# A change to a kernel

A Trainium2 kernel in Tile. Each change is traced through the code before it is run; then its result is given, and at the end why.

## The inputs

From the reference program:

~~~python
D_MODEL = 1024
BATCH = 1
SEQ = 256
DEPTH = 2
CHUNK = 64
Q_BLOCK = 128
HEAD_DIM = 64
FOX_HEADS = 8
FOX_DIM = FOX_HEADS * HEAD_DIM
GLA_HEADS = 4
GLA_DK = 64
GLA_DV = 128
GLA_QK = GLA_HEADS * GLA_DK
GLA_V = GLA_HEADS * GLA_DV
GLA_RANK = 16
GLA_TAU = 16.0
MIX_WIDTH = FOX_DIM + GLA_V
IN_COLS = 3 * FOX_DIM + FOX_HEADS + 2 * GLA_QK + 2 * GLA_V + GLA_RANK
S5_GROUP = 16
S5_GROUPS = D_MODEL // S5_GROUP
S5_STATE = 64
D_FF = 2816
N_EXPERTS = 8
TOP_K = 2
EXPERT_FF = 2816
N_EVEN = (DEPTH + 1) // 2
N_ODD = DEPTH // 2
EPS = 1e-6
DEPTH_2 = 1
CTX_LEN = 256
GRID_W = 64
N_MOD = 6
DA_HEADS = 8
DA_QK = 64
DA_V = 2 * DA_QK
DA_QK_COLS = DA_HEADS * 2 * DA_QK
DA_WIDTH = DA_HEADS * DA_V
ROPE_THETA = 10000.0
ROPE_FREQS = DA_QK // 4
RW_HEADS = 16
RW_HEAD = 64
RW_WIDTH = RW_HEADS * RW_HEAD
RW_W_LORA = 64
RW_A_LORA = 64
RW_G_LORA = 128
RW_SHIFT_CH = 3 * RW_WIDTH + RW_W_LORA + RW_A_LORA + RW_G_LORA
RW_LN_EPS = 64e-5
L2_EPS = 1e-12
N_BRANCH = 2
PEER_HEADS = 8
def setup_inputs(seed=0):
    out = dict(first_inputs(seed))
    for name, value in second_inputs(seed + 1).items():
        if name != "x":
            out[name + "_2"] = value
    return out
def setup_inputs(seed=0):
    import zlib
    import numpy as np
    out = dict(_drawn_inputs(seed))
    spreads = {}
    factors = {'e_gla_b2': 7.483,
     'e_gla_norm': 3.203,
     'o_norm_mix': 4.398,
     'o_mod_mix_b': 3.004,
     'o_lam_re': 64.0,
     'o_b_re': 2.898,
     'o_c_im': 2.9,
     'b_mod_2': 2.897,
     'norm1_g_2': 4.469,
     'q_norm_g_2': 8.0,
     'k_norm_g_2': 8.0,
     'diff_out_g_2': 39.144,
     'rw_w_up_2': 22.558,
     'rw_a_up_2': 4.417,
     'rw_ln_g_2': 55.464,
     'rw_ln_b_2': 64.0,
     'norm2_g_2': 23.744,
     'diff_lambda_2': 2.7,
     'rw_k_a_2': 2.767}
    for name, (base, spread) in spreads.items():
        noise = np.random.default_rng([zlib.crc32(name.encode()), seed]).standard_normal(out[name].shape)
        drawn = base * np.exp(spread * noise) if base else spread * noise
        out[name] = jnp.asarray(drawn.astype(out[name].dtype))
    for name, factor in factors.items():
        out[name] = (out[name] * factor).astype(out[name].dtype)
    return out
~~~

## The kernel

This version passes the check below. Parts that the changes do not touch are left out, as marked.

~~~python
import math
from contextlib import ExitStack
import numpy as np
import concourse.bass as bass
import concourse.tile as tile
from concourse import mybir
F32, F32R = mybir.dt.float32, mybir.dt.float32r
U32 = mybir.dt.uint32
I32 = mybir.dt.int32
AF = mybir.ActivationFunctionType
OP = mybir.AluOpType
AX = mybir.AxisListType
PSUM, DRAM = bass.MemoryType.PSUM, bass.MemoryType.DRAM
T = 256
# ... lines 15 to 33 left out
assert all((n > 64) == (s0 < NPAIR) for _, s0, n in PARTS)
TURN = [(r, g) for a, b in ((0, 5), (0, 6)) for i in range(3) for r, g in ((b, 2 * i), (b, 2 * i + 1), (a, i + 3 * (b - 5)))]
CX = 4
EARLY = -1
# ... lines 38 to 43 stand in the diff
    return np.ascontiguousarray(v.reshape(-1, 128).T)
def xlay(x):
    return np.ascontiguousarray(x.T.reshape(-1, 128, x.shape[0]).transpose(1, 0, 2))
def wlay(w, g=256):
    k, n = w.shape
    return np.ascontiguousarray(w.reshape(k // 128, 128, n // g, g).transpose(2, 1, 0, 3))
def host(inp):
    g = {k: np.asarray(v) for k, v in inp.items()}
    A = {}
    pv = {}
    A["x"] = xlay(g["x"][0])
    eye = np.eye(128, dtype=np.float32)
    A["ident"] = eye
    s = np.arange(128)
    A["cmask"] = np.where(s[None, :] <= s[:, None], 0.0, NEG).astype(np.float32)
    oh = np.zeros((128, 8 * 128), np.float32)
# ... lines 60 to 63 left out
    for i, L in enumerate((64, 32, 16, 8, 4, 2, 1)):
# ... lines 65 to 73 left out
    pv["c2"] = cols(g["c_2"])
    pv["cctx"] = cols(g["c_ctx_2"])
    for n in ("e_norm_mix", "e_norm_ffn", "o_norm_mix", "o_norm_ffn", "final_norm", "norm1_g_2", "norm2_g_2"):
        pv[n] = cols(g[n])
    w = g["e_w_in"][0]
    fq, fk, fv, ff, gq, gk, gv, gg, glr = np.split(w, np.cumsum([512, 512, 512, 8, 256, 256, 512, 512]), axis=1)
    small = np.zeros((1024, 64), np.float32)
# ... lines 81 to 84 left out
    fb = np.zeros((128, 1), np.float32)
# ... lines 86 to 105 left out
        return np.repeat(v.reshape(8, 8, 64), 16, axis=1).transpose(1, 0, 2)
# ... lines 107 to 110 left out
    pv["par16"] = np.stack([(s // 16) % 2 == 0, (s // 16) % 2 == 1], axis=1).astype(np.float32)
    pv["par64"] = np.stack([s < 64, s >= 64], axis=1).astype(np.float32)
    pv["grp16"] = (s[:, None] // 16 == np.arange(8)[None, :]).astype(np.float32)
    pv["router"] = g["o_router"][0].reshape(8, 128, 8).transpose(1, 0, 2).reshape(128, 64)
    pv["iota8"] = np.tile(np.arange(8, dtype=np.float32), (128, 1))
    A["m_gu"] = np.stack([np.concatenate([wlay(g["o_exp_gate"][0][e], 128), wlay(g["o_exp_up"][0][e], 128)], axis=3) for e in range(8)])
    A["m_dn"] = g["o_exp_down"][0].reshape(8, 11, 2, 128, 1024).transpose(0, 1, 3, 2, 4)
    pv["caps"] = np.tile(np.array([32 * u for u in UNITS], np.float32), (128, 1))
    pv["offs"] = np.tile(np.array([OFFS[r] for r in range(8)], np.float32), (128, 1))
    pv["tiebrk"] = np.tile(7.0 - np.arange(8, dtype=np.float32), (128, 1))
    pv["rowslot"] = np.stack([s0 + s % n for _, s0, n in PARTS], axis=1).astype(np.float32)
    A["iotas"] = np.tile(np.arange(NSLOT, dtype=np.float32), (128, 1))
    A["before"] = (s[:, None] < s[None, :]).astype(np.float32)
# ... lines 124 to 127 left out
    dl = np.zeros((128, 4), np.float32)
# ... lines 129 to 131 left out
    bd = (s[:, None] // 64 == s[None, :] // 64).astype(np.float32)
# ... lines 133 to 135 left out
    pm = np.zeros((128, 128), np.float32)
# ... lines 137 to 143 left out
    inv = (np.float32(10000.0) ** (-np.arange(16, dtype=np.float32) / np.float32(16))).astype(np.float32)
    row = (tt // 64).astype(np.float32)
    col = (tt % 64).astype(np.float32)
    axis = ch // 32
    ang = np.where(axis[:, None] == 0, row[None, :], col[None, :]).astype(np.float32) * inv[ch % 16][:, None]
    A["rope"] = np.stack([np.cos(ang), np.sin(ang)], axis=1).astype(np.float32)
# ... lines 150 to 152 left out
    lo = np.concatenate([g["rw_w_up_2"][0], g["rw_a_up_2"][0]], axis=1).transpose(1, 0, 2).reshape(128, 2, 8, 128)
    A["lora"] = np.concatenate([lo, g["rw_g_up_2"][0].reshape(128, 1, 8, 128)], axis=1).transpose(2, 0, 1, 3)
    for n in ("rw_k_k", "rw_k_a", "rw_ln_g", "rw_ln_b"):
        pv[n] = cols(g[n + "_2"])
    pv["r_k"] = cols(g["rw_r_k_2"])
    c64 = np.arange(64)
    st = (c64[:, None] < c64[None, :]).astype(np.float32)
    inc = (c64[:, None] <= c64[None, :]).astype(np.float32)
# ... lines 161 to 167 stand in the diff
    A["w_bb"] = wlay(g["w_branch_b_2"][0])
    A["w_out"] = wlay(g["w_out_2"][0])
    A["wq"] = wlay(g["peer_wq_2"][0])
    A["keys"] = g["peer_keys_2"][0].transpose(3, 0, 1, 2)
    A["iota128"] = np.tile(np.arange(128, dtype=np.float32), (128, 1))
# ... lines 173 to 175 left out
    for n, v in pv.items():
        off[n] = (o, v.shape[1])
        o += v.shape[1]
        parts.append(v)
    A["pv"] = np.concatenate(parts, axis=1)
    return {k: np.ascontiguousarray(v) for k, v in A.items()}, off
class Pair:
    def __init__(self, hi, lo):
        self.hi, self.lo = hi, lo
    def __getitem__(self, i):
        return Pair(self.hi[i], self.lo[i])
class Slots:
    def __init__(self, parts, cols=slice(None)):
        self.parts, self.cols = parts, cols
        self.each = parts[0].hi.shape[1]
    def __getitem__(self, i):
        if isinstance(i[1], slice):
# ... lines 193 to 195 left out
class Ring:
    def __init__(self, pairs):
        self.pairs, self.i = pairs, 0
    def next(self, shape):
        self.i += 1
        p = self.pairs[self.i % len(self.pairs)]
        return Pair(*(t.rearrange("p (a b) -> p a b", b=shape[-1]) for t in (p.hi, p.lo)))
class K:
    def __init__(self, ctx, tc, A, off, out, stop=None):
        self.ctx, self.tc, self.nc, self.A, self.off, self.out, self.stop = ctx, tc, tc.nc, A, off, out, stop
        self.P = ctx.enter_context(tc.tile_pool(name="persist", bufs=1))
        self.bank = "b"
# ... lines 208 to 210 left out
    def psum(self, name="b", bank=None):
        self.n += 1
        return self.ps[bank or self.bank].tile([128, 512], F32, tag="b", name=f"{name}{self.n}")
    def banks(self, c, **n):
        self.ps = {b: c.enter_context(self.tc.tile_pool(name=f"psum_{b}{self.n}", bufs=k, space=PSUM)) for b, k in n.items()}
        self.bank = next(iter(n))
        self.nt = c.enter_context(self.tc.tile_pool(name=f"norm{self.n}", bufs=1, side="right"))
    def wslot(self, src, shape=(128, 8, 256)):
        self.n += 1
        t = self.W.tile([128, 2048], F32, tag="w", name=f"w{self.n}")
        size = int(np.prod(shape[1:]))
        v = t[:, :size]
        if len(shape) == 3:
            v = v.rearrange("p (a b) -> p a b", a=shape[1])
        self.nc.sync.dma_start(v, src)
        return v
    def const(self, name, shape, dt=F32):
        t = self.P.tile(list(shape), dt, name="c_" + name)
        self.nc.sync.dma_start(t, self.A[name])
        return t
    def pvec(self, name, i=None):
        o, n = self.off[name]
        return self.pv[:, o:o + n] if i is None else self.pv[:, o + i:o + i + 1]
    def setup(self):
        nc, P = self.nc, self.P
        self.pv = self.const("pv", [128, sum(n for _, n in self.off.values())])
        self.x = self.P.tile([128, KT, T], F32, name="xT")
        nc.sync.dma_start(self.x, self.A["x"])
        self.ident = self.const("ident", [128, 128])
        self.ones_d = P.tile([128, 128], F32, name="ones_d")
        nc.vector.memset(self.ones_d, 1.0 / D)
        self.ones = P.tile([128, T], F32, name="ones")
# ... lines 243 to 248 left out
    def conds(self, p):
# ... lines 250 to 255 left out
        self.c2 = p.tile([128, KT, 32], F32, name="c2")
# ... lines 257 to 283 left out
        b, self.bank = self.bank, "m"
        self.mods(g0, g1)
        self.bank = b
    def modscale(self, norm, scale, name):
        t = self.P.tile([128, KT], F32, tag="modscale", name=name, bufs=2)
        self.nc.vector.scalar_tensor_tensor(t, scale, 1.0, self.pvec(norm), op0=OP.add, op1=OP.mult)
        return t
    def rstd(self, ps, n=T, scale=1.0, eps=None, name="rs"):
# ... lines 292 to 301 left out
        ps = self.psum("ms")
# ... lines 303 to 307 left out
    def norm(self, x, scale, shift, out, r=None):
# ... lines 309 to 339 left out
    def pair(self, p, shape, name, tags=(None, None), **kw):
# ... lines 341 to 354 left out
    def wT(self, ps, w, h, kt=KT):
# ... lines 356 to 358 left out
        ps = [self.psum(name, b) for b in (self.bank if len(self.bank) == 2 else 2 * self.bank)]
# ... lines 360 to 371 left out
    def wpair(self, src, eng=None):
        _, a, b = src.shape
# ... lines 374 to 397 left out
    def layer0_mix(self, outer):
        nc, tc, A = self.nc, self.tc, self.A
        mod = self.mod
        r = self.stats(self.x)
        with tc.tile_pool(name="modsfirst", bufs=MF) as self.Wm0:
# ... lines 403 to 405 left out
        with ExitStack() as c:
# ... lines 407 to 431 left out
            la = p.tile([128, 2, T], F32, name="la")
# ... lines 433 to 529 left out
    def gla(self, p, tp, gq, gk, gv, gg, b, lmask, mix):
# ... lines 531 to 534 left out
        def diag(lv, lhs, rhs):
            for o in range(2):
                ps = self.psum("gl")
                r = slice(64 * o, 64 * o + 64)
                for half in range(2):
                    sl = slice(128 * half, 128 * half + 128)
                    for m in range(2):
                        c0 = 128 * (2 * half + m)
# ... lines 543 to 545 left out
        for lv, L in enumerate((128, 64, 32, 16, 8, 4, 2, 1)):
            f = tp.tile([128, 2, T], F32, tag="f", name=f"f{L}")
            nb = T // (2 * L)
# ... lines 549 to 590 left out
        nc, tc, A, mod = self.nc, self.tc, self.A, self.mod
# ... lines 592 to 619 left out
        ps = self.psum("gu")
        for j in range(2):
            self.wT(ps[:, 256 * j:256 * j + 256], ws[:, :, 128 * j:128 * j + 128], h)
        t = tp.tile([128, T], F32, tag="sg", name=f"sg{self.n}")
        nc.scalar.activation(t, ps[:, :256], AF.Silu)
        nc.vector.tensor_mul(out, ps[:, 256:512], t)
    def s5_a(self, p, lr, li, dt, n, name):
# ... lines 627 to 630 left out
        mag, co, si, fr, fi, t0, t1, t2 = (tl(i) for i in ("mag", "cos", "sin", "fr", "fi", "t0", "t1", "t2"))
# ... lines 632 to 635 left out
        v.tensor_scalar(t1, t1, 12582912.0, None, op0=OP.subtract)
# ... lines 637 to 641 left out
        nc.scalar.activation(co, t1, AF.Sin, bias=self.halfpi)
# ... lines 643 to 665 left out
    def s5_tables(self, p):
        nc, tc, A = self.nc, self.tc, self.A
# ... lines 668 to 676 left out
        with tc.tile_pool(name="s5pre", bufs=1) as q:
            dte = q.tile([128, 8], F32, name="dte")
            nc.scalar.activation(dte, self.pvec("s5_dtc"), AF.Exp)
            for hf in range(2):
# ... lines 681 to 687 left out
                mag, co, si, fr, fi, t0, t1 = self.s5_a(q, lam[:, 0], lam[:, 1], dtc.rearrange("p t s -> p (t s)"), 256, "ch")
# ... lines 689 to 699 left out
        with tc.tile_pool(name="s5pre2", bufs=1) as q:
# ... lines 701 to 706 left out
            mag, co, si, fr, fi, t0, t1 = self.s5_a(q, self.pvec("s5_lr"), self.pvec("s5_li"), dte, 32, "st")
# ... lines 708 to 743 left out
            pw = q.tile([128, 7, 2, 32], F32, name="pw")
# ... lines 745 to 756 left out
    def layer1_mix(self):
        nc, tc, A, mod = self.nc, self.tc, self.A, self.mod
        v = nc.vector
        sc = self.modscale("o_norm_mix", mod[:, 56:64], "sc2")
        with ExitStack() as c:
# ... lines 762 to 823 left out
            for s in range(4):
                ws = self.wpair(A["s5_glu"][s])
                for m in range(2):
                    ps = self.psum("glu")
                    self.wT(ps[:, :T], ws[:, :, 128 * m:128 * m + 128], yh)
                    sg = tp.tile([128, T], F32, tag="sgm", name=f"sgm{s}{m}")
# ... lines 830 to 834 left out
    def route_begin(self):
        nc, v, mod = self.nc, self.nc.vector, self.mod
        sc = self.moe_sc = self.modscale("o_norm_ffn", mod[:, 80:88], "sc3")
        rt = self.pvec("router").rearrange("p (k e) -> p k e", k=8)
        rw = self.P.tile([128, KT, 8], F32, name="rw")
        v.tensor_mul(rw, rt, sc.rearrange("p (k o) -> p k o", o=1).to_broadcast([128, KT, 8]))
        ps = self.psum("rc")
# ... lines 842 to 845 left out
        ps = self.psum("lg")
# ... lines 847 to 871 left out
        ps, xt, rc = self.routed
# ... lines 873 to 887 left out
        both = q.tile([128, 2, 8], F32, name="both")
# ... lines 889 to 905 left out
        v.tensor_tensor(w8, row(key), col(key), op=OP.is_gt)
        v.tensor_reduce(rank, w8, axis=AX.X, op=OP.add)
        v.tensor_tensor(w8, row(rank), col(io), op=OP.is_equal)
# ... lines 909 to 913 left out
        v.tensor_tensor(w9, row(io), col(rank), op=OP.is_equal)
# ... lines 915 to 944 left out
        nc, tc, A, mod = self.nc, self.tc, self.A, self.mod
# ... lines 946 to 960 left out
                    self.before = q.tile([128, 128], F32, name="before")
# ... lines 962 to 1004 left out
    turn = 0
    def experts(self, wp, tp, hp, xs, xp, tb, order, acc):
        nc, A = self.nc, self.A
# ... lines 1008 to 1070 left out
        for r, g0 in TURN:
# ... lines 1072 to 1087 left out
            for (_, s0, n), ya in zip(parts, live[r]):
                nt = min(128 // n, nf)
                for f0 in range(0, nf, nt):
# ... lines 1091 to 1105 left out
                    sg = tp.tile([128, 128], F32, tag="sg", name=f"msg{self.n}")
# ... lines 1107 to 1120 left out
        for _ in tail:
            pass
    def moe_general(self, sc, gates, acc):
        nc, tc, A = self.nc, self.tc, self.A
        v = nc.vector
        v.memset(acc, 0.0)
        with tc.tile_pool(name="mgenh", bufs=1) as p:
# ... lines 1128 to 1130 left out
        nc, tc, A = self.nc, self.tc, self.A
# ... lines 1132 to 1159 left out
        def tile(name, dt=F32):
            return self.nt.tile([128, T], dt, tag="sq", name=name, bufs=4)
# ... lines 1162 to 1165 left out
        ps = self.psum("ms")
# ... lines 1167 to 1188 left out
    def layer2_mix(self):
        nc, tc, A, mod = self.nc, self.tc, self.A, self.mod
        m2 = mod[:, 96:144]
        with ExitStack() as c:
# ... lines 1193 to 1201 left out
            with ExitStack() as c2:
# ... lines 1203 to 1256 left out
                def gates(i):
                    for t in GATES.get(i, ()):
                        ps = self.psum("gz", "k")
                        self.wT(ps[:, :T], self.w2(50 + t), h2[:, :, T:])
                        sg = self.rt.tile([128, T], F32, tag="sg", name=f"gz{t}", bufs=1)
# ... lines 1262 to 1275 left out
        nc, tc, A = self.nc, self.tc, self.A
        v_ = nc.vector
# ... lines 1278 to 1289 left out
        ps = self.psum("lam")
# ... lines 1291 to 1296 left out
        v_ = nc.vector
        tp = self.dt
        u = self.n
        ps = self.psum("qk")
# ... lines 1301 to 1313 left out
    def diff_head(self, hd, h2, oa):
        nc, A = self.nc, self.A
        v_ = nc.vector
        tp = self.dt
# ... lines 1318 to 1323 left out
        ps = self.psum("v")
        self.wT(ps, self.w2(16 + hd), h2)
        vc = tp.tile([128, 512], F32, tag="e0", name=f"dvc{hd}")
        nc.scalar.copy(vc, ps)
        ps = self.psum("v")
        for i in range(4):
            nc.tensor.transpose(ps[:, 128 * i:128 * i + 128], vc[:, 128 * i:128 * i + 128], self.ident)
        vt = tp.tile([128, 4, 128], F32, tag="v", name=f"dv{hd}")
        nc.scalar.copy(vt, ps.rearrange("p (i c) -> p i c", i=4))
        pTs = []
        for qt in range(2):
            st = tp.tile([128, 8], F32, tag="st", name=f"dst{hd}{qt}", bufs=2)
            es = []
            for m in range(2):
                r = slice(64 * m, 64 * m + 64)
# ... lines 1339 to 1342 left out
                nc.scalar.activation(e, ps, AF.Exp, bias=st[:, m:m + 1], accum_out=st[:, 2 + m:3 + m])
# ... lines 1344 to 1349 left out
            for kt in range(4):
                nc.tensor.transpose(pt[:, 128 * kt:128 * kt + 128], es[0][:, 128 * kt:128 * kt + 128], self.ident)
            pT = tp.tile([128, 512], F32, tag="pT", name=f"dpT{hd}{qt}", bufs=2)
            nc.scalar.copy(pT, pt)
            pTs.append(pT)
        po = self.psum("o")
        for qt, pT in enumerate(pTs):
# ... lines 1357 to 1361 left out
        nc.tensor.matmul(pn[:, :T], self.ones[:, :128], sq[:, :T], start=True, stop=True)
        r = self.rstd(pn[:, :T], scale=1.0 / 128)
# ... lines 1364 to 1366 left out
    def shift(self, ps, j, out):
# ... lines 1368 to 1370 left out
        nc.scalar.activation(out, ps, AF.Copy, scale=w[1])
        nc.vector.scalar_tensor_tensor(out[:, :, 1:], ps[:, :, :T - 1], w[0], out[:, :, 1:], op0=OP.mult, op1=OP.add)
        nc.vector.scalar_tensor_tensor(out[:, :, :T - 1], ps[:, :, 1:], w[2], out[:, :, :T - 1], op0=OP.mult, op1=OP.add)
    def rwkv_setup(self, c, h2):
        nc, tc, A = self.nc, self.tc, self.A
        v_ = nc.vector
        p = self.rp = c.enter_context(tc.tile_pool(name="rw", bufs=1))
        self.rt = c.enter_context(tc.tile_pool(name="rwt", bufs=2))
        def cst(name, shape):
            t = p.tile(shape, F32, name="r_" + name)
            nc.sync.dma_start(t, A[name])
            return t
# ... lines 1383 to 1389 stand in the diff
        v_.memset(self.lneps[:, 1:2], 1e-12)
        self.ka1 = p.tile([128, 8], F32, name="ka1")
        v_.tensor_scalar(self.ka1, self.pvec("rw_k_a"), -1.0, 1.0, op0=OP.mult, op1=OP.add)
        self.hb = p.tile([128, 32], F32, name="hb")
        o = self.off["w0"][0]
        v_.tensor_scalar(self.hb, self.pv[:, o:o + 32], 0.5, None, op0=OP.mult)
        self.pad = [p.tile([128, 16, 64], F32, name=f"pad{i}") for i in range(2)]
# ... lines 1397 to 1402 stand in the diff
        self.shift(ps.rearrange("p (s t) -> p s t", s=2), 24, self.lw)
        nc.scalar.activation(self.lw[0:64], self.lw[0:64], AF.Tanh)
        self.sgd = p.tile([128, 1, T], F32, name="sgd")
        ps = self.psum("gd")
        self.wT(ps[:, :T], self.w2(49), h2[:, :, T:])
        self.shift(ps[:, None, :T], 25, self.sgd)
        nc.scalar.activation(self.sgd, self.sgd, AF.Tanh, scale=0.5)
        v_.tensor_scalar(self.sgd, self.sgd, 0.5, 0.5, op0=OP.mult, op1=OP.add)
    def rw_scores(self, i, h2):
        nc, A = self.nc, self.A
        v_ = nc.vector
        g_ = nc.gpsimd
        p, tp = self.rp, self.rt
        lora = p.tile([128, 3, 128], F32, tag="lora", name=f"lora{i}", bufs=2)
        nc.sync.dma_start(lora, A["lora"][i])
        def proj(name, j, n):
            out = p.tile([128, n // T, T], F32, tag=name, name=f"{name}{i}", bufs=2 if name == "v" else 1)
            ps = self.psum(name, "k")
# ... lines 1421 to 1449 stand in the diff
        r = proj("r", i, T)
        kk = p.tile([128, 2, T], F32, tag="kk", name=f"kk{i}")
        sq = tp.tile([128, 2, T], F32, tag="sq", name=f"ksq{i}", bufs=1)
        v_.tensor_scalar(kk, k, self.pvec("rw_k_k", i), None, op0=OP.mult)
        nc.scalar.activation(sq, kk, AF.Square)
        ps = self.psum("kn")
# ... lines 1456 to 1509 stand in the diff
        ps = self.psum("bo")
        nc.tensor.matmul(ps[:, :T], self.bd, sq[:, 0], start=True, stop=True)
        bg = p.tile([128, 2, T], F32, tag="bg", name=f"bg{i}", bufs=2)
        v_.tensor_mul(bg[:, 0], v[:, 1], ps[:, :T])
        ps = self.psum("gu")
        nc.tensor.matmul(ps[:, :T], lora[:, 2], self.sgd[:, 0], start=True, stop=True)
        nc.scalar.copy(bg[:, 1], ps[:, :T])
        return v, AL, MA, MR, BKt, WC, bg
    def rw_chain(self, i, st, TT, ob):
        nc = self.nc
        v_ = nc.vector
        g_ = nc.gpsimd
        p, tp = self.rp, self.rt
        v, AL, MA, MR, BKt, WC, bg = st
        hb = slice(64 * (i % 2), 64 * (i % 2) + 64)
        y = p.tile([128, 2, T], F32, tag="y", name=f"y{i}")
        S = None
        for c in range(8):
            n = f"{i}_{c}"
            s, cc = divmod(c, 4)
            UV = tp.tile([128, 2, 128], F32, tag="UV", name="UV" + n)
            g_.memset(UV[0:64], 0.0)
            ps = self.psum("vt")
            for d in range(2):
                nc.tensor.transpose(ps[:64, 128 * d:128 * d + 128], v[:, s, 64 * (3 - cc if d else cc):64 * (3 - cc if d else cc) + 64], self.ident)
            nc.scalar.copy(UV[64:128], ps[:64, :256].rearrange("p (d x) -> p d x", d=2))
            R = tp.tile([128, 2, 2, 64], F32, tag="R", name="R" + n)
# ... lines 1537 to 1558 stand in the diff
                        nc.tensor.matmul(ps[rr, 64 * d:64 * d + 64], UV[:, d, rr], MR[:, d, o, cc], start=False, stop=d == o == 1, skip_group_check=True)
                nc.scalar.copy(y[:, :, 64 * cc:64 * cc + 64], ps[:, :128].rearrange("p (d t) -> p d t", d=2))
                if cc == 3:
# ... lines 1562 to 1571 stand in the diff
                v_.tensor_add(Sn, pv, S)
                v_.tensor_mul(Sn, Sn, wc)
            S = Sn
        yt = y
        v_.tensor_add(yt[:, 0], y[:, 0], y[:, 1, ::-1])
        ps = self.psum("mu")
# ... lines 1578 to 1580 left out
        ps = self.psum("var")
        nc.tensor.matmul(ps[:, :T], self.bd, yt[:, 1], start=True, stop=True)
        rs = self.rstd(ps[:, :T], eps=self.lneps[:, 0:1], scale=1.0 / 64)
        v_.tensor_mul(yt[:, 0], yt[:, 0], rs)
        v_.tensor_scalar(yt[:, 0], yt[:, 0], self.pvec("rw_ln_g", i), self.pvec("rw_ln_b", i), op0=OP.mult, op1=OP.add)
        g_.tensor_add(yt[:, 0], yt[:, 0], bg[:, 0])
# ... lines 1587 to 1589 left out
        else:
            nc.sync.dma_start(ob[:, i], yt[:, 1])
    def rw_inverse(self, i, M):
# ... lines 1593 to 1599 stand in the diff
        ps = self.psum("ga")
        for t in range(16):
            for b in range(4):
                nc.tensor.matmul(ps[32 * b:32 * b + 32, 16 * t:16 * t + 16], A[:, :, 16 * b + t], self.ident[:64, 16 * b:16 * b + 16], start=True, stop=True)
# ... lines 1604 to 1607 left out
        for t in range(1, 16):
            v_.tensor_mul(pr[:, :t, :t], G[:, t:t + 1, :t].to_broadcast([128, t, t]), X[:, :t, :t].rearrange("p u s -> p s u"))
            v_.tensor_reduce(X[:, t, :t], pr[:, :t, :t], axis=AX.X, op=OP.add, negate=True)
        for b in range(4):
            rr = slice(32 * b, 32 * b + 32)
            v_.tensor_copy(self.pad[0][rr, :, 16 * b:16 * b + 16], X[rr])
            nc.gpsimd.tensor_copy(self.pad[1][rr, :, 16 * b:16 * b + 16], X[rr].rearrange("p t s -> p s t"))
        hb = 64 * (i % 2)
        half = [slice(hb, hb + 32), slice(hb + 32, hb + 64)]
        hb = slice(hb, hb + 64)
        if i < 2:
            self.TT = self.TT if i else p.tile([128, 32, 64], F32, name="TT")
        TT = self.TT
        Tv = TT[hb].rearrange("p i (b t) -> p t b i", b=4)
        for g in range(4):
            ps = self.psum("tb")
            for t in range(4):
                nc.tensor.transpose(ps[:64, 128 * t:128 * t + 128], self.pad[0][:, 4 * g + t], self.ident)
            e = nc.scalar.copy if g % 2 else v_.tensor_copy
            e(Tv[:, 4 * g:4 * g + 4], ps[:64].rearrange("p (t b i) -> p t b i", t=4, b=4))
        ps = self.psum("tc")
# ... lines 1629 to 1634 left out
        pv = ps[:64].rearrange("p (t i) -> p i t", t=16)
        nc.scalar.activation(T0, pv, AF.Copy, scale=ev[:64])
        v_.tensor_scalar(T2[:, :, 16:32], pv[:32], od[:32], None, op0=OP.mult)
        ps = self.psum("p1")
        for a in range(32):
            for h in range(2):
                rr = slice(32 * h, 32 * h + 32)
                nc.tensor.matmul(ps[rr, 16 * a:16 * a + 16], A[rr, a, rr], T0[rr, a], start=True, stop=True)
        nc.scalar.activation(P1[hb], ps[:64].rearrange("p (i t) -> p i t", i=32), AF.Copy, scale=od[:64])
        p2 = self.psum("p2")
        for a in range(32):
            nc.tensor.matmul(p2[:32, 16 * a:16 * a + 16], TT[half[0], a, 0:32], P1[half[0], a], start=True, stop=True)
        v_.tensor_sub(T2[:, :, 0:16], T0[0:32], p2[:32].rearrange("p (i t) -> p i t", i=32))
        ps = self.psum("p3")
        for a in range(32):
            for h in range(2):
                nc.tensor.matmul(ps[32 * h:32 * h + 16, 16 * a:16 * a + 16], P1[half[h], a], TT[half[h], a, 32 * h + 16:32 * h + 32], start=True, stop=True)
        for h in range(2):
            nc.scalar.activation(TT[half[h], :, 32 * h + 16:32 * h + 32][0:16], ps[32 * h:32 * h + 16].rearrange("p (i t) -> p i t", i=32), AF.Copy, scale=-1.0)
        for g in range(2):
            sl = slice(16 * g, 16 * g + 16)
            ps = self.psum("p4")
            for a in range(16):
                nc.tensor.matmul(ps[32:64, 32 * a:32 * a + 32], A[0:32, 16 * g + a, 32:64], T2[:, 16 * g + a], start=True, stop=True)
            (nc.scalar.copy if g else v_.tensor_copy)(P2[half[1], sl], ps[32:64].rearrange("p (i t) -> p i t", i=16))
            ps = self.psum("p5")
# ... lines 1661 to 1667 stand in the diff
        tp = c.enter_context(tc.tile_pool(name="mgt", bufs=MB))
        ma = c.enter_context(tc.tile_pool(name="mgd", bufs=1, space=DRAM)).tile([128, KT, T], F32, name="ma")
        def load(src, k, name):
            t = tp.tile([128, T], F32, tag="t", name=f"{name}{k}")
            nc.sync.dma_start(t, src[:, k])
            return t
        def sigmoid(i):
            t = load(sz, i, "sg")
# ... lines 1676 to 1683 stand in the diff
        sums = self.rp.tile([128, 2, T], F32, tag="kk", name="sums")
        self.r2 = self.late.tile([128, T], F32, name="r2")
        chain()
# ... lines 1687 to 1690 left out
        for b, wo in enumerate((A["w_ba"], A["w_bb"])):
            for s in range(4):
                self.bank = "d" if b == 0 else ("a", "d", "ki")[s % 3]
                ws = self.wpair(wo[s], nc.gpsimd if b == 0 else None)
                for i, ps in enumerate(self.wT2("br", ws, h2[:, :, T * b:T * b + T]), 2 * s):
                    sg = sigmoid(KT * b + i)
                    v.tensor_mul(sg, ps[:, :T], sg)
                    if b == 0:
                        nc.sync.dma_start(ma[:, i], sg)
                    else:
                        v.tensor_add(sg, sg, load(ma, i, "ma"))
                        self.split(sg, h2[:, i, :T])
        for s in range(4):
            self.bank = ("d", "ki", "a")[s % 3]
            for i, ps in enumerate(self.wT2("res", self.wpair(A["w_out"][s]), h2[:, :, :T]), 2 * s):
# ... lines 1706 to 1711 left out
        ps = self.psum("ms", "k")
        for j in range(2):
            nc.tensor.matmul(ps[:, :T], self.ones_d, sums[:, j], start=j == 0, stop=j == 1)
        nc.scalar.activation(self.r2, ps[:, :T], AF.Sqrt, bias=self.eps)
        v.reciprocal(self.r2, self.r2)
    def peer(self):
        nc, tc, A, mod = self.nc, self.tc, self.A, self.mod
        v_ = nc.vector
# ... lines 1720 to 1722 left out
        with ExitStack() as c:
# ... lines 1724 to 1737 left out
            with ExitStack() as c2:
                self.W = c2.enter_context(tc.tile_pool(name="weights4", bufs=4))
                self.Wh = c2.enter_context(tc.tile_pool(name="weights4h", bufs=8))
                for hd in self.peer_route(c2, h, idx, iota, xd):
# ... lines 1742 to 1749 left out
            with ExitStack() as c2:
# ... lines 1751 to 1799 left out
            xr = act[:, 0:KT]
# ... lines 1801 to 1804 left out
    def peer_route(self, c, h, idx, iota, xd):
        nc, tc, A = self.nc, self.tc, self.A
        v_ = nc.vector
        p = c.enter_context(tc.tile_pool(name="pr", bufs=1))
        tp = c.enter_context(tc.tile_pool(name="prt", bufs=2))
        keys = p.tile([128, 8, 2, 128], F32, name="keys")
        iota16 = iota[:, :16]
        R = p.tile([128, 2, 3, 128], F32, name="routed")
# ... lines 1813 to 1854 left out
        self.bank = "r"
# ... lines 1856 to 1867 left out
        v_ = self.nc.vector
# ... lines 1869 to 1876 left out
    def run(self):
# ... lines 1878 to 1906 left out
        with tc.tile_pool(name="late", bufs=1) as self.late:
# ... lines 1908 to 1911 left out
def body(tc, A, off, out, stop=None):
# ... lines 1913 to 1919 left out
    A = {n: nc.dram_tensor(n, a.shape, mybir.dt.from_np(a.dtype), kind="ExternalInput").ap() for n, a in arrays.items()}
# ... lines 1921 to 1926 left out
~~~

## The check

Each version is built for the chip and then run in the instruction-level simulator with its race detector on. The run must end, and the outputs must be finite and agree with the reference within bounds. A version can fail by a data race, a semaphore race, a deadlock, NaN or inf, wrong values, a read of memory that it has not written, or a refusal by the build. The simulator fills memory that was never written with NaN and refuses most reads of bytes that still belong to an earlier tile. Tile gives a tile its slot at its first write; tiles of one tag take their slots in the order in which the code first writes them, while other ready work may be reordered; a deadlock over slots is found when the kernel is built. The race detector takes semaphore waits and drains, with what follows from them, as order. Queue order serves between TensorE's matmuls and transposes, except in the row-tile case below; on another engine it does not order a compute instruction's write after an earlier compute instruction's read, whatever the distance. It also counts as data races, when nothing orders them, two engines on one PSUM bank and 32-partition quadrant, reads included; two matmuls from different row tiles of one tiling mode into one bank and quadrant; and two Pool instructions in which different Q7 cores both read or both write the same 16 partitions, the cores being counted from each operand's start partition. A wait on an engine's compute instruction covers its earlier compute instructions. Most reads of SBUF or PSUM bytes last written under another tensor's name are refused, padding included.

## Change 1, to the kernel above

~~~diff
--- before.py
+++ after.py
@@ -38,6 +38,7 @@
 GATES = {0: (0, 1), 1: (2, 3), 2: (4, 5), 3: (6, 7), 4: (8, 9), 5: (10, 11), 6: (12, 13, 14, 15)}
 WB, MB = 5, 6
 MF = 8
+ELB, BKB = 1, 2
 TURN += [(r, g) for r in (1, 2, 3, 4, 7) for g in range(6)]
 def cols(v):
     v = np.asarray(v, np.float32).reshape(-1)
@@ -161,7 +162,7 @@
     wm = np.concatenate([st, inc], axis=1)
     A["wmask"] = np.stack([np.concatenate([wm, wm]), np.concatenate([wm, wm[::-1]])], axis=1)
     A["eye32"] = np.tile(np.eye(32, dtype=np.float32), (4, 1))
-    sm = np.ones((128, 2 * T), np.float32)
+    sm = np.ones((128, T), np.float32)
     sm[:, 0::64] = 0.0
     A["smask"] = sm
     A["w_ba"] = wlay(g["w_branch_a_2"][0])
@@ -1383,7 +1384,7 @@
         self.wmask = cst("wmask", [128, 2, 128])
         self.eye32 = cst("eye32", [128, 32])
         xr = self.x.rearrange("p k t -> p (k t)")
-        self.smask = xr[:, 1536:]
+        self.smask = xr[:, 1536:1536 + T]
         nc.sync.dma_start(self.smask, A["smask"])
         self.lneps = p.tile([128, 2], F32, name="lneps")
         v_.memset(self.lneps[:, 0:1], 64e-5)
@@ -1397,6 +1398,7 @@
         self.apart = xr[:, :1536].rearrange("p (c o t) -> p c o t", c=12, o=2)
         for t in self.pad + [self.apart]:
             nc.gpsimd.memset(t, 0.0)
+        self.room = {}
         self.lw = p.tile([128, 2, T], F32, name="lw")
         ps = self.psum("lw")
         self.wT(ps, self.w2(48), h2)
@@ -1421,29 +1423,33 @@
             self.wT(ps[:, :n], self.w2(24 + j), h2 if n > T else h2[:, :, T:])
             self.shift(ps[:, :n].rearrange("p (s t) -> p s t", t=T), j, out)
             return out
-        lw = self.lw.rearrange("p s t -> p (s t)")
+        lw = self.lw
         c0 = math.exp(-0.5)
-        def decays(d):
+        if i < 2:
+            room = {n: p.tile([128] + list(w), F32, tag=f"{n}{i}", name=f"{n}{i}") for n, w in
+                    dict(AL=(3, 2, 4, 64), MA=(2, 2, 2, 4, 64), MR=(2, 2, 4, 64), BKt=(14, 128), WC=(2, 2, 2, 4)).items()}
+            g_.memset(room["WC"], 0.0)
+            self.room[i] = room
+        AL, MA, MR, BKt, WC = (self.room[i % 2][n] for n in ("AL", "MA", "MR", "BKt", "WC"))
+        def decays(s, d):
             pw, pa = self.psum("lo"), self.psum("la")
-            nc.tensor.matmul(pw, lora[0:64, d], lw[0:64], start=True, stop=True)
-            nc.tensor.matmul(pa, lora[64:128, d], lw[64:128], start=True, stop=True)
-            t = tp.tile([128, 7, T], F32, tag="el", name=f"el{i}_{d}", bufs=1)
-            sg, a, Pi = (t[:, 2 * m:2 * m + 2].rearrange("p s t -> p (s t)") for m in range(3))
-            E3 = t[:, 6]
-            nc.scalar.activation(sg, pw, AF.Tanh, bias=self.hb[:, 8 * d + i:8 * d + i + 1], scale=0.5)
-            nc.scalar.activation(a, pa, AF.Tanh, bias=self.hb[:, 16 + 8 * d + i:17 + 8 * d + i], scale=0.5)
-            v_.tensor_scalar(t[:, 0:4], t[:, 0:4], 0.5, 0.5, op0=OP.mult, op1=OP.add)
-            if d == 0:
-                v_.tensor_tensor_scan(Pi, self.smask, sg, 0.0, op0=OP.mult, op1=OP.add)
-            else:
-                v_.tensor_tensor_scan(Pi[:, ::-1], self.smask, sg[:, ::-1], 0.0, op0=OP.mult, op1=OP.add)
+            nc.tensor.matmul(pw[:, :T], lora[0:64, d], lw[0:64, s], start=True, stop=True)
+            nc.tensor.matmul(pa[:, :T], lora[64:128, d], lw[64:128, s], start=True, stop=True)
+            t = tp.tile([128, 4, T], F32, tag="el", name=f"el{i}_{s}{d}", bufs=ELB)
+            sg, a, Pi, E3 = (t[:, m] for m in range(4))
+            nc.scalar.activation(sg, pw[:, :T], AF.Tanh, bias=self.hb[:, 8 * d + i:8 * d + i + 1], scale=0.5)
+            nc.scalar.activation(a, pa[:, :T], AF.Tanh, bias=self.hb[:, 16 + 8 * d + i:17 + 8 * d + i], scale=0.5)
+            v_.tensor_scalar(t[:, 0:2], t[:, 0:2], 0.5, 0.5, op0=OP.mult, op1=OP.add)
+            turn = slice(None, None, -1) if d else slice(None)
+            v_.tensor_tensor_scan(Pi[:, turn], self.smask, sg[:, turn], 0.0, op0=OP.mult, op1=OP.add)
             v_.tensor_sub(sg, Pi, sg)
             nc.scalar.activation(sg, sg, AF.Exp, scale=-c0)
-            nc.scalar.activation(E3, Pi[:, T:], AF.Exp, scale=-c0)
-            ends = Pi.rearrange("p (s c t) -> p s c t", s=2, t=64)
+            if s:
+                nc.scalar.activation(E3, Pi, AF.Exp, scale=-c0)
+            ends = Pi.rearrange("p (c t) -> p c t", t=64)
             for o in range(2):
                 rr = slice(64 * o, 64 * o + 64)
-                nc.scalar.activation(WC[rr, d, o].rearrange("p (s c) -> p s c", s=2), (ends[:, :, ::-1, 0] if d else ends[:, :, :, 63])[rr], AF.Exp, scale=-c0)
+                nc.scalar.activation(WC[rr, s, d, o], (ends[:, ::-1, 0] if d else ends[:, :, 63])[rr], AF.Exp, scale=-c0)
             nc.scalar.activation(Pi, Pi, AF.Exp, scale=c0)
             return sg, a, Pi, E3
         k = proj("k", 8 + i, 512)
@@ -1456,54 +1462,46 @@
         nc.tensor.matmul(ps, self.bd, sq.rearrange("p j t -> p (j t)"), start=True, stop=True)
         rs = self.rstd(ps, 512, eps=self.lneps[:, 1:2])
         v_.tensor_mul(kk, kk, rs.rearrange("p (j t) -> p j t", j=2))
-        AL = p.tile([128, 2, 12, 64], F32, tag="AL", name=f"AL{i}", bufs=2)
-        MA = p.tile([128, 2, 2, 8, 64], F32, tag="MA", name=f"MA{i}", bufs=2)
-        MR = p.tile([128, 2, 2, 4, 64], F32, tag="MR", name=f"MR{i}", bufs=2)
-        BKt = p.tile([128, 2, 7, 128], F32, tag="BKt", name=f"BKt{i}", bufs=2)
-        WC = p.tile([128, 2, 2, 8], F32, tag="WC", name=f"WC{i}", bufs=2)
-        g_.memset(WC, 0.0)
-        for d in range(2):
-            n = f"{i}_{d}"
-            E1, a, E2, E3 = decays(d)
-            t1 = E1
-            def fl(x, s=None):
-                x = x.rearrange("p (s t) -> p s t", t=T) if len(x.shape) == 2 else x
-                if d:
-                    x = x[:, :, ::-1]
-                if s is None:
-                    return x.rearrange("p s (c t) -> p s c t", t=64)
-                return x[:, s].rearrange("p (c t) -> p c t", t=64)
-            BK = tp.tile([128, 8, 2, 64], F32, tag="BK", name="BK" + n, bufs=1)
-            BK5 = BK.rearrange("p (s c) a t -> p s c a t", s=2)
-            ap = self.apart
+        for s, d in ((0, 0), (0, 1), (1, 0), (1, 1)):
+            n = f"{i}_{s}{d}"
+            E1, a, E2, E3 = decays(s, d)
+            def fl(x):
+                return (x[:, ::-1] if d else x).rearrange("p (c t) -> p c t", t=64)
+            BK = tp.tile([128, 4, 2, 64], F32, tag="BK", name="BK" + n, bufs=BKB)
+            ap = self.apart[:, 4:12] if s else self.apart[:, 8 * d:8 * d + 4]
             for o in range(2):
                 rr = slice(64 * o, 64 * o + 64)
-                v_.tensor_mul(ap[rr, :8, o].rearrange("p (s c) t -> p s c t", s=2), fl(kk)[rr], fl(E1)[rr])
-                v_.tensor_mul(ap[rr, 8:, o], fl(r, 0)[rr], fl(E3[:, None], 0)[rr])
-                g_.tensor_copy(AL[rr, d], ap[rr, :, o])
-            g_.tensor_mul(t1, kk.rearrange("p s t -> p (s t)"), a)
-            v_.tensor_mul(BK5[:, :, :, 0], fl(t1), fl(E2))
+                v_.tensor_mul(ap[rr, 0:4, o], fl(kk[:, s])[rr], fl(E1)[rr])
+                if s:
+                    v_.tensor_mul(ap[rr, 4:8, o], fl(r[:, 0])[rr], fl(E3)[rr])
+                    g_.tensor_copy(AL[rr, 1:3, d], ap[rr, :, o].rearrange("p (m c) t -> p m c t", m=2))
+                else:
+                    g_.tensor_copy(AL[rr, 0, d], ap[rr, :, o])
+            g_.tensor_mul(E1, kk[:, s], a)
+            v_.tensor_mul(BK[:, :, 0], fl(E1), fl(E2))
             v_.tensor_scalar(a, a, self.pvec("rw_k_a", i), self.ka1[:, i:i + 1], op0=OP.mult, op1=OP.add)
-            g_.tensor_mul(a, a, k.rearrange("p s t -> p (s t)"))
-            v_.tensor_mul(BK5[:, :, ::-1, 1] if d else BK5[:, :, :, 1], *(x.rearrange("p (s c t) -> p s c t", s=2, t=64) for x in (a, E2)))
-            ps = self.psum("mc")
-            for c in range(4):
-                nc.tensor.matmul(ps[:, 128 * c:128 * c + 128], BK[:, c].rearrange("p a t -> p (a t)"), self.apart[:, c].rearrange("p o t -> p (o t)"), start=True, stop=True)
-            v_.tensor_mul(MA[:, d, :, 0:4].rearrange("p o c t -> p c o t"), ps.rearrange("p (c o t) -> p c o t", c=4, o=2),
-                          self.wmask[:, d, None, None, 0:64].to_broadcast([128, 4, 2, 64]))
-            zz = self.apart.rearrange("p (m c) o t -> p m c (o t)", m=3)
-            for c2 in range(2):
+            g_.tensor_mul(a, a, k[:, s])
+            v_.tensor_mul(BK[:, ::-1, 1] if d else BK[:, :, 1], *(x.rearrange("p (c t) -> p c t", t=64) for x in (a, E2)))
+            if s == 0:
                 ps = self.psum("mc")
-                for c in range(2):
-                    nc.tensor.matmul(ps[:, 256 * c:256 * c + 256], BK[:, 4 + 2 * c2 + c].rearrange("p a t -> p (a t)"), zz[:, 1:3, 2 * c2 + c], start=True, stop=True)
-                pv = ps.rearrange("p (c m o t) -> p m c o t", c=2, m=2, o=2)
-                for m, dst in enumerate((MA[:, d, :, 4 + 2 * c2:6 + 2 * c2], MR[:, d, :, 2 * c2:2 * c2 + 2])):
-                    v_.tensor_mul(dst.rearrange("p o c t -> p c o t"), pv[:, m], self.wmask[:, d, None, None, 64 * m:64 * m + 64].to_broadcast([128, 2, 2, 64]))
-            for s in range(2):
-                ps = self.psum("bt")
-                for c in range(4 - s):
-                    nc.tensor.transpose(ps[:, 128 * c:128 * c + 128], BK[:, 4 * s + c].rearrange("p a s -> p (a s)"), self.ident)
-                nc.scalar.copy(BKt[:, d, 4 * s:4 * s + 4 - s], ps.rearrange("p (c t) -> p c t", c=4)[:, :4 - s])
+                for c in range(4):
+                    nc.tensor.matmul(ps[:, 128 * c:128 * c + 128], BK[:, c].rearrange("p a t -> p (a t)"), ap[:, c].rearrange("p o t -> p (o t)"), start=True, stop=True)
+                v_.tensor_mul(MA[:, 0, d].rearrange("p o c t -> p c o t"), ps.rearrange("p (c o t) -> p c o t", c=4, o=2),
+                              self.wmask[:, d, None, None, 0:64].to_broadcast([128, 4, 2, 64]))
+            else:
+                zz = ap.rearrange("p (m c) o t -> p m c (o t)", m=2)
+                for c2 in range(2):
+                    ps = self.psum("mc")
+                    for c in range(2):
+                        nc.tensor.matmul(ps[:, 256 * c:256 * c + 256], BK[:, 2 * c2 + c].rearrange("p a t -> p (a t)"), zz[:, :, 2 * c2 + c], start=True, stop=True)
+                    pv = ps.rearrange("p (c m o t) -> p m c o t", c=2, m=2, o=2)
+                    for m, dst in enumerate((MA[:, 1, d, :, 2 * c2:2 * c2 + 2], MR[:, d, :, 2 * c2:2 * c2 + 2])):
+                        v_.tensor_mul(dst.rearrange("p o c t -> p c o t"), pv[:, m], self.wmask[:, d, None, None, 64 * m:64 * m + 64].to_broadcast([128, 2, 2, 64]))
+            ps = self.psum("bt")
+            for c in range(4 - s):
+                nc.tensor.transpose(ps[:, 128 * c:128 * c + 128], BK[:, c].rearrange("p a s -> p (a s)"), self.ident)
+            b0 = 8 * s + (4 - s) * d
+            nc.scalar.copy(BKt[:, b0:b0 + 4 - s], ps.rearrange("p (c t) -> p c t", c=4)[:, :4 - s])
         v = proj("v", 16 + i, 512)
         sq = tp.tile([128, 2, T], F32, tag="sq", name=f"bsq{i}", bufs=1)
         v_.scalar_tensor_tensor(sq[:, 0], r[:, 0], self.pvec("r_k", i), k[:, 1], op0=OP.mult, op1=OP.mult)
@@ -1537,22 +1535,22 @@
             ps = self.psum("R")
             if c:
                 for d in range(2):
-                    nc.tensor.matmul(ps[:64, 128 * d:128 * d + 128], AL[:, d, c], S[:, d].rearrange("p o x -> p (o x)"), start=d == 0, stop=False, skip_group_check=True)
+                    nc.tensor.matmul(ps[:64, 128 * d:128 * d + 128], AL[:, s, d, cc], S[:, d].rearrange("p o x -> p (o x)"), start=d == 0, stop=False, skip_group_check=True)
             for d in range(2):
                 for o in range(2):
                     c0_ = 64 * (2 * d + o)
-                    nc.tensor.matmul(ps[:64, c0_:c0_ + 64], MA[:, d, o, c], UV[:, d, 64 * o:64 * o + 64], start=c == d == o == 0, stop=d == o == 1, skip_group_check=True)
+                    nc.tensor.matmul(ps[:64, c0_:c0_ + 64], MA[:, s, d, o, cc], UV[:, d, 64 * o:64 * o + 64], start=c == d == o == 0, stop=d == o == 1, skip_group_check=True)
             v_.tensor_copy(R[hb], ps[:64, :256].rearrange("p (d o x) -> p d o x", d=2, o=2))
             ps = self.psum("U")
             for d in range(2):
                 for o in range(2):
                     c0_ = 64 * (2 * d + o)
-                    nc.tensor.matmul(ps[:64, c0_:c0_ + 64], TT[hb, d, o, c], R[hb, d, o], start=True, stop=True)
+                    nc.tensor.matmul(ps[:64, c0_:c0_ + 64], TT[hb, s, d, o, cc], R[hb, d, o], start=True, stop=True)
             nc.scalar.activation(UV[0:64], ps[:64, :256].rearrange("p (d x) -> p d x", d=2), AF.Copy, scale=-1.0)
             if s:
                 ps = self.psum("Y")
                 for d in range(2):
-                    nc.tensor.matmul(ps[:, 64 * d:64 * d + 64], S[:, d].rearrange("p o x -> p (o x)"), AL[:, d, 8 + cc], start=d == 0, stop=False, skip_group_check=True)
+                    nc.tensor.matmul(ps[:, 64 * d:64 * d + 64], S[:, d].rearrange("p o x -> p (o x)"), AL[:, 2, d, cc], start=d == 0, stop=False, skip_group_check=True)
                 for d in range(2):
                     for o in range(2):
                         rr = slice(64 * o, 64 * o + 64)
@@ -1562,10 +1560,10 @@
                     break
             ps = self.psum("S")
             for d in range(2):
-                nc.tensor.matmul(ps[:, 128 * d:128 * d + 128], BKt[:, d, c], UV[:, d], start=True, stop=True)
+                nc.tensor.matmul(ps[:, 128 * d:128 * d + 128], BKt[:, 8 * s + (4 - s) * d + cc], UV[:, d], start=True, stop=True)
             pv = ps[:, :256].rearrange("p (d o x) -> p d o x", d=2, o=2)
             Sn = p.tile([128, 2, 2, 64], F32, tag="S", name="S" + n, bufs=2)
-            wc = WC[:, :, :, c:c + 1].to_broadcast([128, 2, 2, 64])
+            wc = WC[:, s, :, :, cc:cc + 1].to_broadcast([128, 2, 2, 64])
             if c == 0:
                 v_.tensor_mul(Sn, pv, wc)
             else:
@@ -1593,7 +1591,7 @@
         nc = self.nc
         v_ = nc.vector
         p = self.rp
-        A = M.rearrange("p d o c t -> p (d o c) t")[0:64]
+        A = M.rearrange("p s d o c t -> p (s d o c) t")[0:64]
         ev, od = self.pvec("par16", 0), self.pvec("par16", 1)
         Gp = p.tile([128, 2, 16, 16], F32, tag="T0", name=f"G{i}")
         G, pr = Gp[:, 0], Gp[:, 1]
@@ -1661,7 +1659,7 @@
             for a in range(16):
                 nc.tensor.matmul(ps[0:32, 32 * a:32 * a + 32], P2[half[1], 16 * g + a], TT[half[1], 16 * g + a, 32:64], start=True, stop=True)
             v_.tensor_scalar(TT[half[0], sl, 32:64], ps[:32].rearrange("p (i t) -> p i t", i=16), -1.0, None, op0=OP.mult)
-        return TT.rearrange("p (d o c) t -> p d o c t", d=2, o=2)
+        return TT.rearrange("p (s d o c) t -> p s d o c t", s=2, d=2, o=2)
     def merge(self, c, sz, oa, ob, h2, gate, chain):
         nc, tc, A = self.nc, self.tc, self.A
         v = nc.vector
@@ -1676,8 +1674,7 @@
             nc.gpsimd.tensor_scalar(t, t, 0.5, 0.5, op0=OP.mult, op1=OP.add)
             return t
         room = [self.pair(self.Wh, [128, 512], f"ring{j}", ("wh", "wl")) for j in range(4)]
-        for pool, tag, shape, nb in ((self.rp, "MA", [128, 2, 2, 8, 64], 2), (self.rp, "BKt", [128, 2, 7, 128], 2), (self.rp, "AL", [128, 2, 12, 64], 2), (self.rt, "el", [128, 7, T], 1)):
-            size = int(np.prod(shape[1:]))
+        for pool, tag, size, nb in ((self.rp, "MA0", 2048, 1), (self.rp, "BKt0", 1792, 1), (self.rp, "AL0", 1536, 1), (self.rp, "MR0", 1024, 1), (self.rt, "el", 4 * T, ELB)):
             t = pool.tile([128, size], F32R, tag=tag, name="ring" + tag, bufs=nb)
             room += [Pair(t[:, j:j + 512], t[:, j + 512:j + 1024]) for j in range(0, size - 1023, 1024)]
         self.Wh = Ring(room)
~~~

### Trace

1. The hunks in order.
- Constants `ELB, BKB = 1, 2` set the bufs of tags "el" and "BK".
- Host `smask` shrinks to [128, 256].
- `self.smask = xr[:, 1536:1536 + T]`.
- `self.room = {}`.
- `rw_scores`: AL, MA, MR, BKt and WC become tiles made once per parity (tags AL0, AL1 and so on, bufs 1) and are reused for i ≥ 2. WC is memset only for i < 2. `decays(s, d)` works on 256 columns; "el" is [128, 4, T].
- The scores loop runs over (s, d). BK is [128, 4, 2, 64]. `ap` is a slice of `apart`. The BKt offset is `b0`.
- `rw_chain` re-indexes AL, MA, TT, BKt and WC.
- `rw_inverse` flattens (s d o c) and returns TT in that order.
- `merge` takes ring tiles from tags MA0, BKt0, AL0, MR0 and el.

2. smask. The DMA moves [128, 256] into columns 1536..1791 of `xr`, which match. `sm[:, 0::64] = 0` gives zeros at 0, 64, 128, 192. The reversed scan over one segment restarts at 255, 191, 127, 63. The old reversed scan over 512 columns restarted at the same places within each segment, so Pi is unchanged.

3. `decays`. `pw` and `pa` are separate PSUM tiles, so the row tiles 0:64 and 64:128 write different banks. Only `[:, :T]` is written and read. `t[:, 0:2]` covers sg and a. E3 (`t[:, 3]`) is written only under `if s`, and its only read, `fl(E3)`, is also under `if s`. No unwritten part of "el" is read.

4. WC. `WC[rr, s, d, o]` has shape [64, 4], and `ends[:, :, 63][rr]` is [64, 4]. For d = 1, `ends[:, ::-1, 0]` reverses chunks inside the segment, as the old `ends[:, :, ::-1, 0]` did. Is the single memset enough? The activations write only partitions 0:64 with o = 0 and partitions 64:128 with o = 1. The other blocks are never written after `g_.memset(room["WC"], 0.0)`, and the tile persists in `self.room`. They hold zero for i = 2..7.

5. `apart` has 12 chunks, memset to zero once.
- (0,0): chunks 0:4.
- (0,1): chunks 8:12.
- (1,d): chunks 4:12, with kk·E1 in 4:8 and r·E3 in 8:12.
Each write touches only `[rr, ·, o]`, so the off-diagonal halves stay zero. Every chunk read by a matmul or by the AL copy is rewritten in the same trip just before. Chunks 8:12 are reused by (0,1), (1,0) and (1,1). These are plain write-after-read pairs on a tile that Tile tracks.

6. AL [128, 3, 2, 4, 64]. Index 0 holds kk·E1 for s = 0, index 1 holds kk·E1 for s = 1, index 2 holds r·E3. `AL[rr, 1:3, d]` is [64, 2, 4, 64] with three free dimensions, against `ap[rr, :, o]` split with m = 2. The chain reads `AL[:, s, d, cc]` (old c = 4s + cc) and `AL[:, 2, d, cc]` (old 8 + cc). The two o trips fill both partition halves. The two Pool copies cover partitions 0:64 and 64:128, with source and destination starting on the same partition.

7. BK and fl. `fl(x)` reverses the 256 columns for d = 1 and splits them into chunks, as the old per-segment form did. `BK[:, ::-1, 1]` keeps the chunk reversal without time reversal, matching `BK5[:, :, ::-1, 1]`. E1 is overwritten by `g_.tensor_mul(E1, kk[:, s], a)` after its reads. `a` is rescaled after that read, in the old order.

8. MA and MR. For s = 0, `MA[:, 0, d]` is [128, o, c, t], rearranged to c o t against ps c o t. For s = 1, `zz[:, :, 2*c2 + c]` is [128, 2, 128], which is 256 columns. Half m = 0 (kk·E1) goes to `MA[:, 1, d, :, 2c2:2c2+2]` and half m = 1 (r·E3) goes to MR, matching the old `zz[:, 1:3]`. All 32 MA blocks and 16 MR blocks are written on every call.

9. BKt, 14 slots. `b0` is 0, 4, 8, 11 with lengths 4, 4, 3, 3, ending at 14. The chain reads `8*s + (4-s)*d + cc`. For c = 0 this gives 0 and 4; for c = 3, 3 and 7; for c = 4, 8 and 11; for c = 6, 10 and 13. At c = 7, `if cc == 3: break` leaves before the read. All reads are in range and written.

10. `rw_inverse`. The flat index a = 16s + 8d + 4o + c replaces 16d + 8o + c. The printed lines treat a as a batch index over 32 matrices, and the return uses the same order as `TT[hb, s, d, o, cc]`. Lines 1629 to 1634 are left out.

11. Reuse across i. The old tags had bufs = 2, so scores(i+2) waited for the release of tile i. Now scores(i+2) writes the very tile that inverse(i) and chain(i) read, and the result depends on trace order. Could scores(i+2) be traced before chain(i)? The driver loop is left out. The printed `self.TT` is one tile split by `64 * (i % 2)`, so inverse(i+2) already follows chain(i). The tags v and bg have bufs = 2 and are read by chain(i). If scores(i+2) were traced before chain(i), the old code could have tolerated it only by reordering. Chain(i) traced before scores(i+2) is the order these two-deep buffers suggest, but the printed lines do not prove it.

12. `merge`. The ring tiles now ask for the single slot of MA0, BKt0, AL0 and MR0. The parity-0 tiles are last read by inverse(6) and chain(6). The `chain()` call in `merge` comes after the ring tiles are declared and before their first write, since `wpair` runs later. A slot is given at first write, so every reader of parity-0 tiles is traced earlier whichever chain that call is. Sizes fit: MA0 2048, BKt0 14·128 = 1792, AL0 3·2·4·64 = 1536, MR0 2·2·4·64 = 1024, el 4·256 = 1024. The ranges give 2 + 1 + 1 + 1 + 1 = 6 pairs, against the old 2 + 1 + 1 + 1 = 5. Each pair has 512 + 512 columns inside its tile, for example columns 0..1023 of MR0. The "el" tag is last read in scores(7). MR0 is new to the ring as an F32R tile, built like the others. `wpair`, which fills a pair before use, is mostly left out.

13. Slots within scores. "el" has bufs 1 and four tiles per call. Each tile's readers are in its own trip and need nothing from the next trip. BK has two slots, and its readers are the mc matmuls and bt transposes of the same trip. No cycle forms.

14. Space. The two parity sets equal the old bufs = 2 sets. el drops from 7168 to 4096 bytes per partition. BK is 2 × 2048 bytes against 1 × 4096. The total falls.

15. Weighing. Shapes, indices, zero blocks and slot order all close. The riskiest new access is the rewrite of the persistent room tiles by scores(i+2). It is tracked on the same tile and gives right values if chain(i) is traced first, which the parity split `self.room[i % 2]` shares with the existing `TT[hb]`. The next risk is the ring taking the parity-0 slots, which closes because every reader of the parity-0 tiles is traced before the first `wpair`. The forecast is a pass, with wrong values as the residual risk.

Verdict before the run: it passes the check (chance of passing: 77 in 100).

### Result

The version passed the check.

## Why change 1 passed

A near version failed with a data race:

~~~text
PsumBankConflict: PSUM bank conflict (core 0): PE WRITE(lo1948_18251) and the earlier PE WRITE(lo1948_18251) both use PSUM bank 1, partitions 0-31, and nothing orders them: the earlier instruction is PE instruction #8790 and engine PE is only synchronized with PE instructions through #8764. PSUM collision: two Tensor Engine matmuls from different row tiles (stationary operands at SBUF partitions 0 and 64, tiling mode 64x128) write the same PSUM bank quadrant (partitions 0-127 and 0-127) without ordering. The PE array runs different row tiles of one tiling mode concurrently; on trn2 this is NRT error 1004 (PSUM_COLLISION) at 4 or more fp32 columns per matmul and silently wrong sums at 1-2 col [cut]
~~~

From that version to this one:

~~~diff
--- before.py
+++ after.py
@@ -1433,11 +1433,11 @@
         AL, MA, MR, BKt, WC = (self.room[i % 2][n] for n in ("AL", "MA", "MR", "BKt", "WC"))
         def decays(s, d):
-            ps = self.psum("lo")
-            nc.tensor.matmul(ps[:, :T], lora[0:64, d], lw[0:64, s], start=True, stop=True)
-            nc.tensor.matmul(ps[:, T:], lora[64:128, d], lw[64:128, s], start=True, stop=True)
+            pw, pa = self.psum("lo"), self.psum("la")
+            nc.tensor.matmul(pw[:, :T], lora[0:64, d], lw[0:64, s], start=True, stop=True)
+            nc.tensor.matmul(pa[:, :T], lora[64:128, d], lw[64:128, s], start=True, stop=True)
             t = tp.tile([128, 4, T], F32, tag="el", name=f"el{i}_{s}{d}", bufs=ELB)
             sg, a, Pi, E3 = (t[:, m] for m in range(4))
-            nc.scalar.activation(sg, ps[:, :T], AF.Tanh, bias=self.hb[:, 8 * d + i:8 * d + i + 1], scale=0.5)
-            nc.scalar.activation(a, ps[:, T:], AF.Tanh, bias=self.hb[:, 16 + 8 * d + i:17 + 8 * d + i], scale=0.5)
+            nc.scalar.activation(sg, pw[:, :T], AF.Tanh, bias=self.hb[:, 8 * d + i:8 * d + i + 1], scale=0.5)
+            nc.scalar.activation(a, pa[:, :T], AF.Tanh, bias=self.hb[:, 16 + 8 * d + i:17 + 8 * d + i], scale=0.5)
             v_.tensor_scalar(t[:, 0:2], t[:, 0:2], 0.5, 0.5, op0=OP.mult, op1=OP.add)
             turn = slice(None, None, -1) if d else slice(None)
~~~

The most fragile place is `decays(s, d)`. The change cuts each low-rank matmul to 256 columns, so the two results would fit side by side in one [128, 512] PSUM tile. But the stationary operands `lora[0:64, d]` and `lora[64:128, d]` start at SBUF partitions 0 and 64, so they are different row tiles, and both outputs cover partitions 0-127.

The rule stands in the check and in the Trainium skill, "PSUM — Partial Sum Buffer": two TensorE writes from different row tiles of one tiling mode must not reach one bank and quadrant unordered, and disjoint columns do not help. Queue order does not cover this pair.

The line that keeps it right is `pw, pa = self.psum("lo"), self.psum("la")`. Each tile is 512 fp32 columns, one whole 2 KiB bank, and two live tiles never share a bank.

The near version wrote `ps[:, :T]` and `ps[:, T:]` of a single `self.psum("lo")`. Its message names both writes as `lo1948_18251` in bank 1, with "stationary operands at SBUF partitions 0 and 64, tiling mode 64x128", which are those two matmuls. Message and skill page agree: error 1004 at 4 or more columns, and these write 256. A chip run of either version is not run.

The trace in hindsight. Step 3 decided it: "`pw` and `pa` are separate PSUM tiles, so the row tiles 0:64 and 64:128 write different banks", which is the line the near version lacks. The BKt offsets 0, 4, 8, 11, the 6 ring pairs taken from reused tags against 5, and 7168 to 4096 bytes for "el" recount correctly.

Steps 10, 11 and 12 rested on left-out lines: part of `rw_inverse`, the driver loop, and `wpair`. The pass settles them for the simulator: the reused `self.room[i % 2]` tiles give right values, and the ring takes the parity-0 slots without deadlock. Step 15 ranked the room reuse as riskiest and did not list the bank split.

To carry over. When a change narrows matmul outputs so that two would fit in one PSUM tile, check the start partitions of their stationary operands. If they are different row tiles of one tiling mode writing the same partitions and nothing orders them, check that each still has its own PSUM tile, since separate columns of one bank do not keep them apart.
